# A change to a kernel

A Trainium2 kernel in raw Bass. Each change is traced through the code before it is run; then its result is given, and at the end why.

## The inputs

From the reference program:

~~~python
D_MODEL = 1024
BATCH = 1
SEQ = 256
DEPTH = 2
ATT_HEAD_DIM = D_MODEL // 16
FOX_HEADS = 4
MLSTM_HEADS = 4
MLSTM_HEAD_DIM = D_MODEL // 8
MOBA_HEADS = 4
FOX_W = FOX_HEADS * ATT_HEAD_DIM
MLSTM_W = MLSTM_HEADS * MLSTM_HEAD_DIM
MOBA_W = MOBA_HEADS * ATT_HEAD_DIM
MIX_W = FOX_W + MLSTM_W + MOBA_W
IN_SPLITS = [FOX_W, FOX_W, FOX_W, FOX_HEADS,
             MLSTM_W, MLSTM_W, MLSTM_W, MLSTM_HEADS, MLSTM_HEADS, MLSTM_W,
             MOBA_W, MOBA_W, MOBA_W]
IN_W = sum(IN_SPLITS)
ROPE_DIM = ATT_HEAD_DIM // 4
ROPE_THETA = 500000.0
Q_BLOCK = 128
MLSTM_CHUNK = 128
CONV_WIDTH = 4
MOBA_BLOCK = 256
MOBA_TOPK = 3
N_GROUPS = 4
EXPERTS_PER_GROUP = 8
N_EXPERTS = N_GROUPS * EXPERTS_PER_GROUP
EXPERT_TOPK = 2
D_EXPERT = 512
MOE_BLOCK = 128
ALPHA = (2 * DEPTH) ** 0.25
BETA = (8 * DEPTH) ** -0.25
EPS = 1e-5
kernel_name = 'hymba_fox_mlstm_moba_hmoe_deepnorm'
_drawn_inputs = setup_inputs
def setup_inputs(seed: int = 0) -> dict:
    key = jax.random.key(seed)
    ks = jax.random.split(key, 24)
    nrm = lambda k, shape, scale: jax.random.normal(k, shape, jnp.float32) * scale
    L, D = DEPTH, D_MODEL
    return {
        'x': nrm(ks[0], (BATCH, SEQ, D), 1.0),
        'positions': jnp.broadcast_to(jnp.arange(SEQ, dtype=jnp.int32)[None, :], (BATCH, SEQ)),
        'w_in': nrm(ks[1], (L, D, IN_W), D ** -0.5),
        'b_fox_f': 1.0 + nrm(ks[2], (L, FOX_HEADS), 0.1),
        'b_mlstm_i': nrm(ks[3], (L, MLSTM_HEADS), 0.1),
        'b_mlstm_f': 3.0 + nrm(ks[4], (L, MLSTM_HEADS), 0.5),
        'conv_w': nrm(ks[5], (L, CONV_WIDTH, 2 * MLSTM_W), CONV_WIDTH ** -0.5),
        'g_fox': 1.0 + nrm(ks[6], (L, FOX_W), 0.1),
        'g_mlstm': 1.0 + nrm(ks[7], (L, MLSTM_W), 0.1),
        'g_moba': 1.0 + nrm(ks[8], (L, MOBA_W), 0.1),
        'w_out': nrm(ks[9], (L, MIX_W, D), MIX_W ** -0.5 * BETA),
        'ln1_g': 1.0 + nrm(ks[10], (L, D), 0.1),
        'ln1_b': nrm(ks[11], (L, D), 0.02),
        'w_grp': nrm(ks[12], (L, D, N_GROUPS), D ** -0.5),
        'b_grp': nrm(ks[13], (L, N_GROUPS), 0.01),
        'w_exp_router': nrm(ks[14], (L, D, N_GROUPS, EXPERTS_PER_GROUP), D ** -0.5),
        'b_exp_router': nrm(ks[15], (L, N_GROUPS, EXPERTS_PER_GROUP), 0.01),
        'w_gate': nrm(ks[16], (L, N_EXPERTS, D, D_EXPERT), D ** -0.5),
        'w_up': nrm(ks[17], (L, N_EXPERTS, D, D_EXPERT), D ** -0.5),
        'w_down': nrm(ks[18], (L, N_EXPERTS, D_EXPERT, D), D_EXPERT ** -0.5 * BETA),
        'ln2_g': 1.0 + nrm(ks[19], (L, D), 0.1),
        'ln2_b': nrm(ks[20], (L, D), 0.02),
    }
def setup_inputs(seed=0):
    import zlib
    import numpy as np
    out = dict(_drawn_inputs(seed))
    spreads = {}
    factors = {'b_fox_f': 3.953, 'b_mlstm_i': 64.0, 'b_grp': 39.542, 'b_exp_router': 15.067}
    for name, (base, spread) in spreads.items():
        noise = np.random.default_rng([zlib.crc32(name.encode()), seed]).standard_normal(out[name].shape)
        drawn = base * np.exp(spread * noise) if base else spread * noise
        out[name] = jnp.asarray(drawn.astype(out[name].dtype))
    for name, factor in factors.items():
        out[name] = (out[name] * factor).astype(out[name].dtype)
    return out
~~~

## The kernel

This version passes the check below. Parts that the changes do not touch are left out, as marked.

~~~python
from contextlib import ExitStack
import math
import concourse.bass as bass
from concourse import mybir
ALU = mybir.AluOpType
ACT = mybir.ActivationFunctionType
F32 = mybir.dt.float32
BF16 = mybir.dt.bfloat16
I32 = mybir.dt.int32
AXX = mybir.AxisListType.X
P = 128
SEQ, D, DEPTH = 256, 1024, 2
TT = SEQ // P
KT = D // P
FH, FD = 4, 64
MH, MD = 4, 128
CONV = 4
ROPE_HALF = 8
NG, EG, NE, DE = 4, 8, 32, 512
# ... lines 20 to 25 stand in the diff
BIG = 1e30
# ... lines 27 to 33 stand in the diff
ACT_READ = [1, 2, 3, 4, 4, 4, 5, 6]
PAR_DMAS = 15
GCOL, LN1, LN2, PRM = 32, 40, 56, 72
class Steps:
    def __init__(self, eng, sem, base):
        self.eng, self.sem, self.base, self.n = eng, sem, base, 0
    def __call__(self, ins):
        self.n += 1
        ins.then_inc(self.sem, 1)
        self.eng.wait_ge(self.sem, self.base + self.n)
# ... lines 44 to 53 left out
def load_at(i):
    r, what = divmod(i, 3)
    return ((r + 1, "gate"), (r, "down"), (r + 1, "up"))[what]
# ... lines 57 to 66 left out
        for part in range(4):
# ... lines 68 to 81 left out
def build(nc, A, out):
    ctx = ExitStack()
    with ctx:
        def sb(name, shape, dt=F32):
# ... lines 86 to 104 stand in the diff
        rowsel = sb("rowsel", [3 * 8, 8], BF16)
        ident = sb("ident", [P, P])
# ... lines 107 to 119 stand in the diff
        ge = sb("ge", [P, 2, KT])
        pos_i = sb("pos_i", [P, TT], I32)
# ... lines 122 to 124 left out
        kk = sb("kk", [P, TT, ROPE_HALF])
        ang_s = sb("ang_s", [P, TT, ROPE_HALF])
# ... lines 127 to 144 stand in the diff
        em = sb("em", [P, 4, 2])
        mhalf = sb("mhalf", [P, TT])
        ms = sb("ms", [P, TT, HEADS])
        bns = sb("bns", [P, TT, 2, 6])
# ... lines 149 to 155 stand in the diff
        d4 = sb("d4", [P, TT, NG])
# ... lines 157 to 216 stand in the diff
        consts_ready = sem("consts_ready")
# ... lines 218 to 226 left out
        proj = sem("proj")
# ... lines 228 to 235 left out
        p_tr, pt_ready, pv_done, o_read = sem("p_tr"), sem("pt_ready"), sem("pv_done"), sem("o_read")
        y_gated, squared, y_ready = sem("y_gated"), sem("squared"), sem("y_ready")
# ... lines 238 to 242 left out
        masks_ready, counts, cnt_ready = sem("masks_ready"), sem("counts"), sem("cnt_ready")
# ... lines 244 to 249 stand in the diff
        low_used, last_half = sem("low_used"), sem("last_half")
        combined, silued, h_ready, h_tr, hT_ready = sem("combined"), sem("silued"), sem("h_ready"), sem("h_tr"), sem("hT_ready")
        wt_ready, y_dve, y_act = sem("wt_ready"), sem("y_dve"), sem("y_act")
        acc_done = sem("acc_done")
        out_sem = sem("out_sem")
        dve_held, act_held, pe_held, pool_held = sem("dve_held"), sem("act_held"), sem("pe_held"), sem("pool_held")
        block = ctx.enter_context(nc.Block())
        def bc(ap, shape):
            return ap.to_broadcast(shape)
        def slot(s, n=CH):
            return ring[:, s, 0:KT * n].rearrange("p (k n) -> p k n", k=KT)
        @block.sync
        def _(sp):
            with nc.allow_non_contiguous_dma(reason="256 positions"):
                sp.dma_start(pos_i[:, :], A["positions"][0].rearrange("(t p) -> p t", p=P)).then_inc(pos_in, 16)
            sp.dma_start(x[:, :, :], A["x"][0].rearrange("(t p) d -> p t d", p=P)).then_inc(x_in, 16)
            def load_chunk(l, c):
                s = slot(SLOT_OF[c])
                if c >= 8:
                    src = A["w_out"][l].rearrange("(k p) n -> p k n", k=KT)[:, :, (c - 8) * CH:(c - 7) * CH]
                    sp.dma_start(s[:, :, :], src).then_inc(chunk_in[c], 16)
                    return
                at = 0
                for a, b in COLS[c]:
                    src = A["w_in"][l].rearrange("(k p) n -> p k n", k=KT)[:, :, a:b]
                    sp.dma_start(s[:, :, at:at + b - a], src).then_inc(chunk_in[c], 16)
                    at += b - a
            def load_pair(l, u, part, e):
                w = {"gate": "w_gate", "up": "w_up", "down": "w_down"}[part]
                for q in range(2):
                    rows = slice(e[q], e[q] + 1) if isinstance(e[q], int) else bass.ds(e[q], 1)
                    src = A[w][l].rearrange("e (p k) n -> e p (k n)", p=P)[rows]
# ... lines 282 to 291 stand in the diff
            sp.wait_ge(par_issued, 1)
            done = 0
# ... lines 294 to 333 stand in the diff
                sp.wait_ge(x_done[tt], 1)
                sp.dma_start(out[0].rearrange("(t p) d -> t p d", p=P)[tt], x[:, tt, :]).then_inc(out_sem, 16)
            sp.wait_ge(out_sem, 16 * TT)
        @block.gpsimd
        def _(pool):
# ... lines 339 to 344 left out
            st(g.affine_select(out=ident[:, :], in_=ident[:, :], compare_op=ALU.not_equal, fill=1.0,
                               base=0, pattern=[[-1, P]], channel_multiplier=1))
            g.tensor_copy(identb[:, :], ident[:, :]).then_inc(ident_ready, 1)
# ... lines 348 to 369 stand in the diff
            g.affine_select(out=tri65[:, 0:NE], in_=tri65[:, 0:NE], compare_op=ALU.is_gt, fill=0.0,
                            base=0, pattern=[[1, NE]], channel_multiplier=-1)
            for i in range(2):
                st(g.affine_select(out=rowsel[:, :], in_=rowsel[:, :], compare_op=ALU.not_equal, fill=1.0,
                                   base=-8 * i, pattern=[[-1, 8]], channel_multiplier=1))
            g.affine_select(out=rowsel[:, :], in_=rowsel[:, :], compare_op=ALU.not_equal, fill=1.0,
# ... lines 376 to 382 stand in the diff
                st = Steps(pool, pool_step, l * POOL_LAYER_STEPS)
# ... lines 384 to 397 left out
                def powers(n, of, to):
                    pool.wait_ge(var_ready, 6 * l + n + 1)
                    g.tensor_tensor(to, of, bc(mhalf[:, 0:1], of.shape) if len(of.shape) == 2 else
                                    bc(mhalf[:, :].unsqueeze(2), of.shape), ALU.pow).then_inc(rstd_ready, 1)
                def pick(r, dynamic, only=range(2)):
# ... lines 403 to 406 left out
                    last.then_inc(xg_ready, 1)
                def pick_rows():
                    pool.wait_ge(windows_ready, l + 1)
                    pool.wait_ge(tail_zero, l + 1)
                    pool.wait_ge(xs_dve, KT // 2 * (l + 1))
                    pool.wait_ge(xs_act, KT // 2 * (l + 1))
                    pool.sem_inc(pool_held, 1)
                    pick(0, None, (1,))
# ... lines 415 to 423 stand in the diff
                            pool.sem_inc(pool_held, 1)
                            pick(b, r + b)
                powers(0, ms[:, :, 0:2 * FH], ms[:, :, 0:2 * FH])
                powers(1, ms[:, :, 2 * FH:HEADS], ms[:, :, 2 * FH:HEADS])
                for q in range(2):
# ... lines 429 to 434 stand in the diff
                        pick_rows()
# ... lines 436 to 439 left out
        def _(act):
# ... lines 441 to 453 left out
            for l in range(DEPTH):
                st = Steps(act, act_step, l * ACT_LAYER_STEPS)
                evac_tr(l, 0)
                with nc.allow_non_contiguous_dma(reason="small parameters"):
                    act.dma_start(prm[0:GCOL, :], A["conv_w"][bass.ds(l, 1)].rearrange("a j (c p) -> (a j c) p", p=P)).then_inc(par_in, 16)
                    for i, n in enumerate(("b_fox_f", "b_mlstm_i", "b_mlstm_f")):
                        act.dma_start(bias12[:, 4 * i:4 * i + 4], A[n][bass.ds(l, 1)].to_broadcast([P, 4])).then_inc(par_in, 16)
                    for n, lo, hi in (("g_fox", GCOL, GCOL + 2), ("g_mlstm", GCOL + 2, GCOL + 6), ("g_moba", GCOL + 6, LN1),
                                      ("ln1_g", LN1, LN1 + 8), ("ln1_b", LN1 + 8, LN2), ("ln2_g", LN2, LN2 + 8), ("ln2_b", LN2 + 8, PRM)):
                        act.dma_start(prm[lo:hi, :], A[n][bass.ds(l, 1)].rearrange("a (k p) -> (a k) p", p=P)).then_inc(par_in, 16)
                    for i, n in enumerate(("ln1_g", "ln1_b")):
                        act.dma_start(ge[:, i, :], A[n][bass.ds(l, 1)].rearrange("a (p k) -> (a p) k", k=KT)).then_inc(par_in, 16)
                    act.dma_start(rb36[:, 0:NG], A["b_grp"][bass.ds(l, 1)].to_broadcast([P, NG])).then_inc(par_in, 16)
# ... lines 467 to 528 left out
                for what, n, part in mixer_order():
# ... lines 530 to 537 left out
                    elif what == "ropek":
                        act.wait_ge(rope_tr, 2 * l + 2)
                        a.activation(kb[:, :, :].rearrange("p c t -> p (c t)"), ps[7][:, :], ACT.Copy).then_inc(kb_ready, 1)
# ... lines 541 to 545 left out
                last.then_inc(squared, 1)
# ... lines 547 to 564 left out
                for k in range(1, KT, 2):
                    act.wait_ge(gathered, KT * l + k + 1)
                    a.activation(xs[:, k, 0:2 * SEQ], ps[4 + k % 4][:, :], ACT.Identity, bias=ge[:, 1, k:k + 1],
# ... lines 568 to 575 stand in the diff
                act.wait_ge(rows_ps, 2 * l + 2)
                a.activation(wrow.rearrange("p k t -> p (k t)"), ps[7][:, :], ACT.Copy).then_inc(rows_act, 1)
                with act.Fori(0, pairs - 1) as i:
                    n = act.snap(done + i)
                    act.wait_ge(gate_used, n + 2)
                    act.wait_ge(h_ready, n + 1)
                    a.activation(sil, ps[4][:, :], ACT.Silu).then_inc(silued, 1)
                    act.wait_ge(down_used, n + 1)
                    a.activation(ym[:, CH:2 * CH], ps[7][:, :], ACT.Copy).then_inc(y_act, 1)
                end = act.snap(done + pairs)
                act.wait_ge(down_used, end)
                a.activation(ym[:, CH:2 * CH], ps[7][:, :], ACT.Copy).then_inc(y_act, 1)
# ... lines 588 to 590 left out
        def _(dve):
            d = nc.vector
            st = Steps(dve, dve_setup, 0)
            for i in range(2):
                d.memset(cw[:, LN2 + KT * i:LN2 + KT * (i + 1)], 1.0 - i).then_inc(ln_unit, 1)
# ... lines 596 to 624 left out
            for l in range(DEPTH):
# ... lines 626 to 789 left out
                d.tensor_tensor(d4[:, :, :], lg[:, :, 0:NG], bc(gmx[:, :, :], [P, TT, NG]), ALU.subtract).then_inc(gdiff, 1)
# ... lines 791 to 808 left out
                d.tensor_tensor(mall[:, :, :], oh[:, 0], oh[:, 1], ALU.add).then_inc(masks_ready, 1)
# ... lines 810 to 812 left out
                d.tensor_copy(cnts[:, :], cnt).then_inc(cnt_ready, 1)
                st(d.tensor_scalar(novt[:, :], cnt, float(SLOTS), None, ALU.is_gt))
                st(d.scalar_tensor_tensor(novt[:, :], cnt, 2.0 * SLOTS, novt[:, :], ALU.is_gt, ALU.add))
                d.scalar_tensor_tensor(novt[:, :], cnt, 3.0 * SLOTS, novt[:, :], ALU.is_gt, ALU.add).then_inc(novt_ready, 1)
                dve.wait_ge(starts_ps, l + 1)
                rank = ps[5][:, 0:TT * NE].rearrange("p (t e) -> p t e", t=TT)
                def by_choice(of):
                    return of.unsqueeze(1).unsqueeze(1).to_broadcast([P, 2, TT, NE])
                d.tensor_copy(tabw[:, NE + EXTRA:NE + EXTRA + 1], total[:, :])
                d.tensor_copy(tabw[:, 0:NE], ps[6][0:1, 0:NE]).then_inc(windows_ready, 1)
                st(d.tensor_copy(starts[:, 0:NE], ps[6][:, 0:NE]))
                st(d.tensor_tensor(dall[:, :, :], rank, bc(starts[:, 0:NE].unsqueeze(1), [P, TT, NE]), ALU.add))
                for k in range(2):
                    last = d.tensor_tensor(sel[:, k], oh[:, k], dall[:, :, :], ALU.mult)
                st(last)
# ... lines 828 to 833 stand in the diff
                for tt in range(TT):
                    last = d.scalar_tensor_tensor(hot[:, tt, :], iota_f[:, :], dsort[:, 1, tt, :], hot[:, tt, :],
                                                  ALU.is_equal, ALU.add)
                last.then_inc(hot_ready, 1)
                def rows_in(k):
                    dve.wait_ge(gathered, KT * l + k + 1)
# ... lines 840 to 846 left out
                st(d.tensor_reduce(first[:, :, :, :], sel[:, :, :, :], AXX, ALU.add))
                rows_in(0)
                st(d.tensor_tensor(dst[:, :, :, :], dsort[:, :, :, :], first[:, :, :, :], ALU.subtract))
                for k in range(2):
# ... lines 851 to 857 stand in the diff
                    last = d.tensor_tensor(sel[:, k], oh[:, k], bc(base_e[:, :].unsqueeze(1), [P, TT, NE]), ALU.mult)
                st(last)
                st(d.tensor_reduce(first[:, :, :, :], sel[:, :, :, :], AXX, ALU.add))
# ... lines 861 to 867 left out
                st(d.tensor_tensor(wgt[:, 1], wgt[:, 0], ex[:, :, :], ALU.mult))
# ... lines 869 to 894 stand in the diff
                d.tensor_copy(pcur[:, :], pcol[:, :])
                dve.wait_ge(rows_ps, 2 * l + 1)
                d.tensor_copy(drow.rearrange("p k t -> p (k t)"), ps[6][:, :]).then_inc(rows_dve, 1)
                dve.wait_ge(rows_dve, l + 1)
# ... lines 899 to 906 stand in the diff
                    dve.wait_ge(up_used, n + 1)
                    dve.wait_ge(silued, n + 1)
                    d.tensor_tensor(hid, sil, ps[5][:, :], ALU.mult).then_inc(h_ready, 1)
                    dve.wait_ge(h_tr, n + 1)
                    d.tensor_copy(hT.rearrange("p k s -> p (k s)"), ps[5][:, :]).then_inc(hT_ready, 1)
# ... lines 912 to 914 left out
                    d.tensor_tensor(wt, wt, w2, ALU.add).then_inc(wt_ready, 1)
                    sp_(d.tensor_scalar(pcur[:, :], pcur[:, :], float(2 * SLOTS), None, ALU.add))
                    dve.wait_ge(low_used, n + 1)
                    d.tensor_copy(ym[:, 0:CH], ps[6][:, :]).then_inc(y_dve, 1)
                    assert sp_.n == DVE_PAIR_STEPS, sp_.n
                layer_norm(1, lambda tt, half: dve.wait_ge(acc_done, 4 * l + 2 * half + tt + 1))
                assert st.n == DVE_LAYER_STEPS, st.n
            dve.wait_ge(ln_in, 32)
            for tt in range(TT):
                dve.wait_ge(normed, 4 * DEPTH + tt + 1)
# ... lines 925 to 928 left out
        def _(pe):
# ... lines 930 to 946 left out
            for l in range(DEPTH):
# ... lines 948 to 1095 left out
                for tt in range(TT):
                    for k in range(KT):
                        last = t.matmul(ps[5][:, tt * 64:tt * 64 + NG + NE], xT[:, k, tt * P:(tt + 1) * P], wr[:, k, :],
                                        start=(k == 0), stop=(k == KT - 1))
                last.then_inc(logits, 1)
                residual(0)
                keep_warm(4, WARM_CHOOSE)
# ... lines 1103 to 1110 stand in the diff
                pe.wait_ge(novt_ready, l + 1)
                t.matmul(ps[7][:, 0:2 * NE + 1], novt[:, :], tri65[:, :], start=True, stop=True).then_inc(over_ps, 1)
# ... lines 1113 to 1115 left out
                for k in range(KT):
                    if k >= 4:
                        pe.wait_ge((xs_dve, xs_act)[k % 2], KT // 2 * l + k // 2 - 1)
# ... lines 1119 to 1121 left out
                    last.then_inc(gathered, 1)
# ... lines 1123 to 1128 left out
                def combine_last(n):
                    pe.wait_ge(wt_ready, n + l + 1)
                    for half, made in ((0, y_dve), (1, y_act)):
                        pe.wait_ge(made, n + l + 1)
                        for tt in range(TT):
# ... lines 1134 to 1145 stand in the diff
                    for f in range(FT):
                        last = t.transpose(ps[5][:, f * P:(f + 1) * P], hid[:, f:DE:FT], ident[:, :])
                    last.then_inc(h_tr, 1)
                def add_rows(n):
                    pe.wait_ge(y_dve, n + l + 1)
                    pe.wait_ge(y_act, n + l + 1)
                    pe.wait_ge(wt_ready, n + l + 1)
                    combine()
                def down(n, i, final=False):
                    pe.wait_ge(hT_ready, n + 1)
                    for half in range(2):
                        if half == 1 and final:
# ... lines 1158 to 1169 stand in the diff
                    pe.wait_ge(xg_ready, n + 2)
                    pe.wait_ge(silued, n + 1)
                    spread(4, i, rows).then_inc(gate_used, 1)
                    turn(n)
# ... lines 1174 to 1189 stand in the diff
                    for k in range(2):
                        for tt in range(TT):
# ... lines 1192 to 1218 stand in the diff
def kernel(**inputs):
# ... lines 1220 to 1233 left out
~~~

## The check

Each version is built for the chip and then run in the instruction-level simulator with its race detector on. The run must end, and the outputs must be finite and agree with the reference within bounds. A version can fail by a data race, a semaphore race, a deadlock, NaN or inf, wrong values, a read of memory that it has not written, or a refusal by the build. The simulator fills memory that was never written with NaN and refuses most reads of bytes that still belong to an earlier tile.

## Change 1, to the kernel above

~~~diff
--- before.py
+++ after.py
@@ -20,6 +20,8 @@
 FT = DE // P
 SLOTS = 64
 EXTRA = 8
+FIRST, BODY, UNITS = 5, 10, 5
+ENTRIES = NE + 2 * BODY
 WIDE = 2 * SEQ + SLOTS
 ALPHA = (2 * DEPTH) ** 0.25
 EPS = 1e-5
@@ -27,7 +29,8 @@
 CH = 512
 NCHUNK = 10
 HEADS = 2 * FH + MH
-SLOT_OF = [0, 1, 2, 3, 4, 5, 6, 7, 6, 7]
+SLOT_OF = [6, 7, 0, 1, 2, 3, 4, 5, 6, 7]
+GROUPS, DONE, PAIRS, FINAL = ENTRIES, ENTRIES + 1, ENTRIES + 2, ENTRIES + 3
 COLS = [[(0, 512)], [(512, 772), (2308, 2316)], [(2828, 3340)], [(3340, 3596)], [(772, 1284)],
         [(1284, 1796)], [(1796, 2308)], [(2316, 2828)]]
 DVE_READ = [1, 2, 3, 4, 5, 6, 7, 7]
@@ -86,19 +89,24 @@
             return ctx.enter_context(nc.sbuf_tensor(name, shape, dt))
         def sem(name):
             return ctx.enter_context(nc.semaphore(name))
-        ring = sb("ring", [P, 8, KT * CH])
+        ring = sb("ring", [P, 2 * UNITS, KT * CH])
         x = sb("xres", [P, TT, D])
-        arena = sb("arena", [P, 5120])
-        bufa = arena[:, 0:2048]
-        bufe = arena[:, 2048:3072]
+        xf = x[:, :, :].rearrange("p t d -> p (t d)")
+        arena = sb("arena", [P, KT * WIDE])
         bufb = sb("bufb", [P, 2048])
-        bufc = sb("bufc", [P, 2048])
-        bufd = sb("bufd", [P, 1024])
-        qf, kf, qb, kb = (arena[:, 3072 + 512 * i:3584 + 512 * i].rearrange("p (c t) -> p c t", c=FH // 2)
+        bufh = sb("bufh", [P, 1024])
+        bufr = sb("bufr", [P, 1024])
+        lent = ring[:, 8:10, :].rearrange("p s n -> p (s n)")
+        bufc = lent[:, 0:2048]
+        qf, kf, qb, kb = (lent[:, 2048 + 512 * i:2560 + 512 * i].rearrange("p (c t) -> p c t", c=FH // 2)
                           for i in range(4))
-        Pm = sb("Pm", [P, 2, 3 * P])
-        Wm = sb("Wm", [P, 3 * P])
-        catT = sb("catT", [3 * 8, SEQ], BF16)
+        bufe = lent[:, 4096:5120]
+        Pm = lent[:, 5120:5888].rearrange("p (b n) -> p b n", b=2)
+        Wm = lent[:, 5888:6272]
+        bufd = lent[:, 6272:7296]
+        junk = lent[:, 7296:7808].rearrange("p (i t d) -> p i t d", i=4, t=TT)
+        prm = lent[0:PRM, 7808:7936]
+        catT = lent[0:3 * 8, 7952:8080].bitcast(BF16)
         gate8 = sb("gate8", [P, TT, 8])
         rest8 = sb("rest8", [P, TT, 8])
         gpad = sb("gpad", [P, TT, 3 * 8], BF16)
@@ -107,13 +115,11 @@
         identb = sb("identb", [P, P], BF16)
         maskb = sb("maskb", [P, P], BF16)
         tri_incl = sb("tri_incl", [P, P])
-        tri_strict = sb("tri_strict", [P, P])
         alpha_i = sb("alpha_i", [P, P])
-        iota_f = sb("iota_f", [P, 2 * SEQ])
+        iota_e = sb("iota_e", [P, NE])
         desc = sb("desc", [P, NE])
         base_e = sb("base_e", [P, NE])
         tri65 = sb("tri65", [NE, 2 * NE + 1])
-        iot8 = sb("iot8", [1, EXTRA * NE])
         pcol_i = sb("pcol_i", [P, 1], I32)
         pcol = sb("pcol", [P, 1])
         ones = sb("ones", [P, 1])
@@ -127,18 +133,16 @@
         ang_c = sb("ang_c", [P, TT, ROPE_HALF])
         cos = sb("cos", [P, TT, ROPE_HALF])
         sin = sb("sin", [P, TT, ROPE_HALF])
-        prm = sb("prm", [PRM, P])
         cw = sb("cw", [P, PRM])
-        bias12 = sb("bias12", [P, 12])
+        bias12 = lent[:, 7936:7948]
         rb36 = sb("rb36", [P, 36])
-        wr = sb("wr", [P, KT, NG + NE])
-        junk = sb("junk", [P, 4, TT, FD])
+        wr = bufh[:, 0:KT * (NG + NE)].rearrange("p (k e) -> p k e", k=KT)
         junk_m = bufc[:, 0:1024].rearrange("p (t n) -> p t n", t=TT)
-        z12 = sb("z12", [P, TT, 12])
-        az = sb("az", [P, TT, 8])
-        mn = sb("mn", [P, TT, 8])
-        ls = sb("ls", [P, TT, 8])
-        bcum = sb("bcum", [P, TT, 4])
+        z12 = bufr[:, 716:740].rearrange("p (t n) -> p t n", t=TT)
+        az = bufr[:, 740:756].rearrange("p (t n) -> p t n", t=TT)
+        mn = bufr[:, 756:772].rearrange("p (t n) -> p t n", t=TT)
+        ls = bufr[:, 772:788].rearrange("p (t n) -> p t n", t=TT)
+        bcum = bufr[:, 788:796].rearrange("p (t n) -> p t n", t=TT)
         nmx = sb("nmx", [P, 4, 2])
         stat = sb("stat", [P, 4, 2])
         rinv = sb("rinv", [P, 4, 2])
@@ -149,7 +153,7 @@
         mv = sb("mv", [P, TT, 2])
         rstd = sb("rstd", [P, TT])
         nmr = sb("nmr", [P, TT])
-        lg = sb("lg", [P, TT, 36])
+        lg = bufr[:, 0:72].rearrange("p (t n) -> p t n", t=TT)
         r1 = sb("r1", [P, TT, 1])
         g4 = sb("g4", [P, TT, NG])
         e4 = sb("e4", [P, TT, NG])
@@ -157,60 +161,61 @@
         s4 = sb("s4", [P, TT, 1])
         gmx = sb("gmx", [P, TT, 1])
         v12 = sb("v12", [P, 2, TT, 1])
-        emk = sb("emk", [P, TT, NE])
-        eq = sb("eq", [P, TT, NE])
-        oh = sb("oh", [P, 2, TT, NE])
-        mall = sb("mall", [P, TT, NE])
+        emk = bufr[:, 72:136].rearrange("p (t n) -> p t n", t=TT)
+        eq = bufr[:, 136:200].rearrange("p (t n) -> p t n", t=TT)
+        oh = bufr[:, 328:456].rearrange("p (i t n) -> p i t n", i=2, t=TT)
+        mall = bufr[:, 200:264].rearrange("p (t n) -> p t n", t=TT)
         dd = sb("dd", [P, TT, 1])
         ex = sb("ex", [P, TT, 1])
         wgt = sb("wgt", [P, 2, TT, 1])
         dst = sb("dst", [P, 2, TT, 1])
-        novt = Wm[0:NE, 2 * P:3 * P]
-        cnts = Wm[0:NE, P:2 * P]
-        starts = sb("starts", [P, 3 * NE + 1])
-        delta = sb("delta", [P, NE])
-        dall = sb("dall", [P, TT, NE])
-        sel = sb("sel", [P, 2, TT, NE])
+        novt = bufb[0:NE, P:2 * P]
+        cnts = bufb[0:NE, 0:P]
+        starts = bufr[:, 584:681]
+        delta = bufr[:, 684:716]
+        dall = bufr[:, 264:328].rearrange("p (t n) -> p t n", t=TT)
+        sel = bufr[:, 456:584].rearrange("p (i t n) -> p i t n", i=2, t=TT)
         dsort = sb("dsort", [P, 2, TT, 1])
         first = sb("first", [P, 2, TT, 1])
         beyond = sb("beyond", [P, 2, TT, 1])
         wst = sb("wst", [1, NE])
         tabx = sb("tabx", [1, EXTRA])
-        tabw = sb("tabw", [1, NE + EXTRA + 1], I32)
+        tabw = sb("tabw", [1, ENTRIES + 1], I32)
         pcur = sb("pcur", [P, 1])
-        tabf = sb("tabf", [1, 48])
-        tabi = sb("tabi", [1, 48], I32)
+        tabf = sb("tabf", [1, ENTRIES + 4])
+        tabi = sb("tabi", [1, ENTRIES + 4], I32)
         total = sb("total", [1, 1])
-        xT = bufa[:, :].rearrange("p (k t) -> p k t", k=KT)
+        xT = arena[:, 0:2048].rearrange("p (k t) -> p k t", k=KT)
         y = x[:, :, :]
         lnp = ring[:, 0, 0:2 * D].rearrange("p (i n) -> p i n", i=2)
         v = bufb[:, :].rearrange("p (t n) -> p t n", t=TT)
         yT = bufb[:, :].rearrange("p (k t) -> p k t", k=KT)
         drow = bufb[:, 0:512].rearrange("p (k t) -> p k t", k=2)
         wrow = bufb[:, 512:1024].rearrange("p (k t) -> p k t", k=2)
-        sil = bufb[:, 1024:1536]
-        hid = bufb[:, 1536:2048]
+        sil = xf[:, 0:512]
+        hid = xf[:, 512:1024]
+        ym = xf[:, 1024:2048]
+        iota_f = bufb[:, 1024:1536]
+        iota_fi = bufb[:, 1536:2048].bitcast(I32)
         qkm = bufc[:, :].rearrange("p (c t) -> p c t", c=8)
-        hot = bufc[:, 0:1024].rearrange("p (t s) -> p t s", t=TT)
+        hot = bufh[:, 0:1024].rearrange("p (t s) -> p t s", t=TT)
         xs = arena[:, 0:KT * WIDE].rearrange("p (k s) -> p k s", k=KT)
         xg = [[piece.rearrange("p (k s) -> p k s", k=KT) for piece in two] for two in
-              ((bufc[:, 0:512], bufc[:, 512:1024]), (arena[:, 4608:5120], Pm.rearrange("p b n -> p (b n)")[:, 256:768]))]
-        ym = bufc[:, 1024:2048]
+              ((bufb[:, 1024:1536], bufb[:, 1536:2048]), (bufh[:, 0:512], bufh[:, 512:1024]))]
         sg = bufd[:, :].rearrange("p (t n) -> p t n", t=TT)
-        hT = bufd[:, 0:512].rearrange("p (k s) -> p k s", k=FT)
-        wt = bufd[:, 768:1024]
+        hT = bufr[:, 0:512].rearrange("p (k s) -> p k s", k=FT)
+        wt = bufr[:, 512:768]
+        w2 = bufr[:, 768:1024]
         bqk = bufd[:, :].rearrange("p (t n) -> p t n", t=TT)
         PT = bufe[:, 0:768].rearrange("p (b n) -> p b n", b=2)
         rt = bufe[:, 768:1024].rearrange("p (i h d) -> p i h d", i=4, h=8)
-        cmp8 = Wm[0:1, 0:EXTRA * NE].rearrange("p (b e) -> p b e", b=EXTRA)
-        iota_i = bufc[:, 0:2 * SEQ].bitcast(I32)
+        cmp8 = bufb[0:1, 2 * P:2 * P + EXTRA * NE].rearrange("p (b e) -> p b e", b=EXTRA)
+        iota_i = bufc[:, 0:NE].bitcast(I32)
         desc_i = bufc[:, 512:512 + NE].bitcast(I32)
-        iot8_i = bufc[0:1, 1024:1024 + EXTRA * NE].bitcast(I32)
-        w2 = Pm[:, 0, 0:SEQ]
         ps = [ctx.enter_context(nc.psum_tensor(f"ps{i}", [P, 512], F32)) for i in range(8)]
         x_in, pos_in = sem("x_in"), sem("pos_in")
         chunk_in = [sem(f"chunk_in{c}") for c in range(NCHUNK)]
-        expert_in = [sem(f"expert_in{u}") for u in range(4)]
+        expert_in = [sem(f"expert_in{u}") for u in range(UNITS)]
         par_issued = sem("par_issued")
         par_in, wr_in, ln_in, ln_unit = sem("par_in"), sem("wr_in"), sem("ln_in"), sem("ln_unit")
         inv_ready, ident_ready = sem("inv_ready"), sem("ident_ready")
@@ -244,6 +249,7 @@
         novt_ready, starts_ps, over_ps = sem("novt_ready"), sem("starts_ps"), sem("over_ps")
         dst_ready, rows_ps, rows_dve, rows_act = sem("dst_ready"), sem("rows_ps"), sem("rows_dve"), sem("rows_act")
         table_ready = sem("table_ready")
+        iota_int, iota_ready = sem("iota_int"), sem("iota_ready")
         windows_ready, hot_ready, tail_zero = sem("windows_ready"), sem("hot_ready"), sem("tail_zero")
         gathered, xs_dve, xs_act, xg_ready = sem("gathered"), sem("xs_dve"), sem("xs_act"), sem("xg_ready")
         gate_used, up_used, down_used = sem("gate_used"), sem("up_used"), sem("down_used")
@@ -282,10 +288,10 @@
                     sp.dma_start(ring[:, 2 * u + q, :],
                                  src.rearrange("a p n -> (a p) n")).then_inc(expert_in[u], 16)
             def load_last(l, e):
-                for half, landed in ((0, expert_in[3]), (1, last_half)):
+                for half, landed in ((0, expert_in[2]), (1, last_half)):
                     for q in range(2):
                         src = A["w_down"][l].rearrange("e (p f) n -> e p f n", p=P)[bass.ds(e[q], 1)]
-                        sp.dma_start(ring[:, 6 + q, :].rearrange("p (f n) -> p f n", f=FT)[:, :, half * CH:(half + 1) * CH],
+                        sp.dma_start(ring[:, 4 + q, :].rearrange("p (f n) -> p f n", f=FT)[:, :, half * CH:(half + 1) * CH],
                                      src.rearrange("a p f n -> (a p) f n")[:, :, half * CH:(half + 1) * CH]).then_inc(landed, 16)
             load_chunk(0, 0)
             load_chunk(0, 1)
@@ -294,40 +300,45 @@
             for l in range(DEPTH):
                 for c in range(0 if l else 2, 8):
                     if l > 0:
-                        used, n = ((gate_used, done), (down_used, done_but_1), (up_used, done), (down_used, done))[c // 2]
+                        used, n = ((up_used, done_but_1), (down_used, done_but_1), (up_used, done), (down_used, done))[c // 2]
                         sp.wait_ge(used, n)
                     load_chunk(l, c)
+                for c in (8, 9):
+                    sp.wait_ge(proj, NCHUNK * l + c - 7)
+                    load_chunk(l, c)
                 for u, (part, e) in enumerate((("gate", (0, 1)), ("up", (0, 1)), ("gate", (2, 3)))):
-                    sp.wait_ge(proj, NCHUNK * l + 2 * u + 2)
+                    sp.wait_ge(proj, NCHUNK * l + 2 * u + 4)
                     load_pair(l, u, part, e)
-                for c in (8, 9):
-                    sp.wait_ge(proj, NCHUNK * l + c - 1)
-                    load_chunk(l, c)
+                sp.wait_ge(squared, 9 * (l + 1))
+                sp.wait_ge(pv_done, HEADS * (l + 1))
+                load_pair(l, 4, "up", (2, 3))
                 sp.wait_ge(proj, NCHUNK * l + 10)
                 load_pair(l, 3, "down", (0, 1))
-                sp.wait_ge(table_ready, l + 1)
-                groups = sp.value_load(tabi[0:1, 40:41], min_val=NE // 8, max_val=(NE + EXTRA) // 8)
-                def load_group(r0, count):
-                    for i in range(3, 3 + count):
-                        r, part = load_at(i)
-                        if (i, count) == (9, 7):
-                            r, part = 3, "down"
+                def load_next(i, r0=None):
+                    r, part = load_at(i)
+                    e = (2 * r, 2 * r + 1)
+                    old, freed = load_at(i - UNITS) if i > 3 else (0, "gate")
+                    n = done + old + 1
+                    if r0 is not None:
                         e = [sp.value_load(tabi[0:1, bass.ds(2 * r0 + 2 * r + q, 1)], min_val=0, max_val=NE - 1)
                              for q in range(2)]
-                        before, freed = load_at(i - 4) if i > 3 else (0, "up")
-                        sp.wait_ge({"gate": gate_used, "up": up_used, "down": down_used}[freed], done + r0 + before + 1)
-                        if (i, count) == (9, 7):
-                            load_last(l, e)
-                        else:
-                            load_pair(l, (i + 2) % 4, part, e)
-                sp.wait_ge(gate_used, done + 1)
-                load_pair(l, 0, "up", (2, 3))
-                with sp.Fori(0, groups - 1) as i:
-                    load_group(4 * i, 12)
-                last = sp.value_load(tabi[0:1, 43:44], min_val=NE // 2 - 4, max_val=(NE + EXTRA) // 2 - 4)
-                load_group(last, 7)
-                done_but_1, done = sp.snap(done + last + 3), sp.snap(done + last + 4)
-            sp.wait_ge(gate_used, done)
+                        n = n + r0
+                    sp.wait_ge({"gate": gate_used, "up": up_used, "down": down_used}[freed], n)
+                    load_pair(l, (i + 2) % UNITS, part, e)
+                for i in range(3, 3 * FIRST):
+                    load_next(i)
+                sp.wait_ge(table_ready, l + 1)
+                groups = sp.value_load(tabi[0:1, GROUPS:GROUPS + 1], min_val=1, max_val=2)
+                with sp.Fori(0, groups) as i:
+                    r0 = sp.snap(BODY * i)
+                    for i in range(3 * FIRST, 3 * (FIRST + BODY)):
+                        load_next(i, r0)
+                final = sp.value_load(tabi[0:1, FINAL:FINAL + 1], min_val=FIRST + BODY, max_val=FIRST + 2 * BODY)
+                e = [sp.value_load(tabi[0:1, bass.ds(2 * final + q, 1)], min_val=0, max_val=NE - 1) for q in range(2)]
+                sp.wait_ge(down_used, done + final - 1)
+                load_last(l, e)
+                done_but_1, done = sp.snap(done + final), sp.snap(done + final + 1)
+            sp.wait_ge(down_used, done_but_1)
             for i, name in enumerate(("ln2_g", "ln2_b")):
                 sp.dma_start(lnp[:, i, :], A[name][DEPTH - 1:DEPTH].to_broadcast([P, D])).then_inc(ln_in, 16)
             for tt in range(TT):
@@ -348,22 +359,19 @@
             g.memset(mhalf[:, :], -0.5).then_inc(normed, 1)
             g.memset(ones[:, :], 1.0).then_inc(normed, 1)
             g.memset(tri_incl[:, :], 1.0)
-            g.memset(tri_strict[:, :], 1.0)
+            g.memset(tabw[:, :], 0.0)
+            g.memset(tabf[:, :], float(NE - 1))
             g.memset(maskb[:, :], 0.0)
             g.memset(tri65[:, :], 1.0)
             g.memset(rowsel[:, :], 0.0)
             g.memset(total[:, :], 0.0)
-            g.iota(iota_i[:, :], pattern=[[1, 2 * SEQ]], base=0, channel_multiplier=0)
+            g.iota(iota_i[:, :], pattern=[[1, NE]], base=0, channel_multiplier=0)
             g.iota(desc_i[:, :], pattern=[[-1, NE]], base=NE, channel_multiplier=0)
-            g.iota(iot8_i[:, :], pattern=[[1, EXTRA], [0, NE]], base=0, channel_multiplier=0)
-            st(g.iota(pcol_i[:, :], pattern=[[0, 1]], base=0, channel_multiplier=1))
-            g.tensor_copy(iota_f[:, :], iota_i[:, :])
+            st(g.iota(pcol_i[:, :], pattern=[[0, 1]], base=1, channel_multiplier=1))
+            g.tensor_copy(iota_e[:, :], iota_i[:, :])
             g.tensor_copy(desc[:, :], desc_i[:, :])
-            g.tensor_copy(iot8[:, :], iot8_i[:, :])
             g.tensor_copy(pcol[:, :], pcol_i[:, :])
             g.affine_select(out=tri_incl[:, :], in_=tri_incl[:, :], compare_op=ALU.is_ge, fill=0.0,
-                            base=0, pattern=[[1, P]], channel_multiplier=-1)
-            g.affine_select(out=tri_strict[:, :], in_=tri_strict[:, :], compare_op=ALU.is_gt, fill=0.0,
                             base=0, pattern=[[1, P]], channel_multiplier=-1)
             g.affine_select(out=maskb[:, :], in_=maskb[:, :], compare_op=ALU.is_ge, fill=-BIG,
                             base=0, pattern=[[-1, P]], channel_multiplier=1)
@@ -376,7 +384,7 @@
                             base=-16, pattern=[[-1, 8]], channel_multiplier=1)
             st(g.affine_select(out=tri65[:, NE:2 * NE], in_=tri65[:, NE:2 * NE], compare_op=ALU.is_ge, fill=0.0,
                                base=0, pattern=[[1, NE]], channel_multiplier=-1))
-            g.tensor_scalar(base_e[:, :], iota_f[:, 0:NE], float(SLOTS), None, ALU.mult)
+            g.tensor_scalar(base_e[:, :], iota_e[:, :], float(SLOTS), None, ALU.mult)
             g.tensor_scalar(alpha_i[:, :], ident[:, :], ALPHA, None, ALU.mult).then_inc(consts_ready, 1)
             pool.wait_ge(trig, 2)
             for l in range(DEPTH):
@@ -415,9 +423,9 @@
                     pick(1, None)
                     pool.wait_ge(table_ready, l + 1)
                     pool.sem_inc(pool_held, 1)
-                    groups = pool.value_load(tabi[0:1, 40:41], min_val=NE // 8, max_val=(NE + EXTRA) // 8)
-                    done = pool.value_load(tabi[0:1, 41:42], min_val=0, max_val=DEPTH * (NE + EXTRA) // 2)
-                    with pool.Fori(0, 2 * groups - 1) as i:
+                    groups = pool.value_load(tabi[0:1, GROUPS:GROUPS + 1], min_val=1, max_val=2)
+                    done = pool.value_load(tabi[0:1, DONE:DONE + 1], min_val=0, max_val=DEPTH * ENTRIES // 2)
+                    with pool.Fori(0, FIRST * groups + 2) as i:
                         r = pool.snap(2 * i + 2)
                         for b in range(2):
                             pool.wait_ge(up_used, done + 2 * i + (b + 1))
@@ -429,6 +437,10 @@
                     for tt in range(TT):
                         powers(2 + 2 * q + tt, mv[:, tt, 1:2], rstd[:, tt:tt + 1])
                     if q == 0:
+                        pool.wait_ge(proj, NCHUNK * (l + 1))
+                        g.iota(iota_fi, pattern=[[1, 2 * SEQ]], base=1, channel_multiplier=0).then_inc(iota_int, 1)
+                        pool.wait_ge(iota_int, l + 1)
+                        g.tensor_copy(iota_f, iota_fi).then_inc(iota_ready, 1)
                         pool.wait_ge(gathered, KT * l + 1)
                         pool.sem_inc(pool_held, 1)
                         g.memset(xs[:, :, 2 * SEQ:WIDE], 0.0).then_inc(tail_zero, 1)
@@ -568,8 +580,8 @@
                                  scale=ge[:, 0, k:k + 1]).then_inc(xs_act, 1)
                 act.wait_ge(table_ready, l + 1)
                 act.sem_inc(act_held, 1)
-                pairs = act.value_load(tabi[0:1, 42:43], min_val=NE // 2, max_val=(NE + EXTRA) // 2)
-                done = act.value_load(tabi[0:1, 41:42], min_val=0, max_val=DEPTH * (NE + EXTRA) // 2)
+                pairs = act.value_load(tabi[0:1, PAIRS:PAIRS + 1], min_val=NE // 2, max_val=ENTRIES // 2)
+                done = act.value_load(tabi[0:1, DONE:DONE + 1], min_val=0, max_val=DEPTH * ENTRIES // 2)
                 first_pair = act.snap(done + 1)
                 act.wait_ge(gate_used, first_pair)
                 a.activation(sil, ps[4][:, :], ACT.Silu).then_inc(silued, 1)
@@ -828,6 +840,7 @@
                 st(d.tensor_reduce(dsort[:, :, :, :], sel[:, :, :, :], AXX, ALU.add))
                 dve.wait_ge(over_ps, l + 1)
                 d.tensor_copy(starts[:, NE:3 * NE + 1], ps[7][:, 0:2 * NE + 1])
+                dve.wait_ge(iota_ready, l + 1)
                 for tt in range(TT):
                     last = d.tensor_scalar(hot[:, tt, :], iota_f[:, :], dsort[:, 0, tt, :], None, ALU.is_equal)
                 st(last)
@@ -851,7 +864,7 @@
                     last = d.tensor_tensor(sel[:, k], oh[:, k], bc(delta[:, :].unsqueeze(1), [P, TT, NE]), ALU.mult)
                 st(last)
                 st(d.tensor_reduce(beyond[:, :, :, :], sel[:, :, :, :], AXX, ALU.add))
-                st(d.scalar_tensor_tensor(beyond[:, :, :, :], dst[:, :, :, :], float(SLOTS), beyond[:, :, :, :], ALU.is_ge, ALU.mult))
+                st(d.scalar_tensor_tensor(beyond[:, :, :, :], dst[:, :, :, :], float(SLOTS + 1), beyond[:, :, :, :], ALU.is_ge, ALU.mult))
                 rows_in(2)
                 st(d.tensor_tensor(dst[:, :, :, :], dst[:, :, :, :], beyond[:, :, :, :], ALU.add))
                 for k in range(2):
@@ -869,26 +882,25 @@
                 d.tensor_tensor(dst[:, :, :, :], dst[:, :, :, :], first[:, :, :, :], ALU.add).then_inc(dst_ready, 1)
                 rows_in(6)
                 st(d.tensor_tensor(cmp8[:, :, :], bc(starts[0:1, 2 * NE:3 * NE].unsqueeze(1), [1, EXTRA, NE]),
-                                   iot8[:, :].rearrange("p (b e) -> p b e", b=EXTRA), ALU.is_le))
+                                   bc(iota_e[0:1, 0:EXTRA].unsqueeze(2), [1, EXTRA, NE]), ALU.is_le))
                 st(d.tensor_reduce(tabf[:, NE:NE + EXTRA], cmp8[:, :, :], AXX, ALU.add))
                 st(d.tensor_scalar(tabf[:, NE:NE + EXTRA], tabf[:, NE:NE + EXTRA], float(NE - 1), None, ALU.min))
                 st(d.scalar_tensor_tensor(wst[:, :], starts[0:1, NE:2 * NE], -float(SLOTS), starts[0:1, 0:NE], ALU.mult, ALU.add))
                 for b in range(EXTRA):
-                    last = d.tensor_scalar(cmp8[:, b, :], iota_f[0:1, 0:NE], tabf[:, NE + b:NE + b + 1], None, ALU.is_equal)
+                    last = d.tensor_scalar(cmp8[:, b, :], iota_e[0:1, :], tabf[:, NE + b:NE + b + 1], None, ALU.is_equal)
                 st(last)
                 st(d.tensor_tensor(cmp8[:, :, :], cmp8[:, :, :], bc(wst[:, :].unsqueeze(1), [1, EXTRA, NE]), ALU.mult))
                 st(d.tensor_reduce(tabx[:, :], cmp8[:, :, :], AXX, ALU.add))
                 st(d.tensor_tensor(tabx[:, :], tabx[:, :], base_e[0:1, 1:1 + EXTRA], ALU.add))
                 d.tensor_scalar(tabw[:, NE:NE + EXTRA], tabx[:, :], 0.0, float(2 * SEQ), ALU.max, ALU.min)
-                d.tensor_copy(tabf[:, 0:NE], iota_f[0:1, 0:NE])
-                d.tensor_copy(tabf[:, 44:45], total[:, :])
-                d.tensor_scalar(tabf[:, 41:42], total[:, :], 4.0, None, ALU.mult)
-                st(d.tensor_scalar(tabf[:, 40:41], starts[0:1, 3 * NE:3 * NE + 1], 0.0, float(NE // 8), ALU.is_gt, ALU.add))
-                d.tensor_scalar(tabf[:, 43:44], tabf[:, 40:41], 4.0, -4.0, ALU.mult, ALU.add)
-                d.tensor_scalar(tabf[:, 45:46], tabf[:, 40:41], -1.0, None, ALU.add)
-                st(d.tensor_scalar(tabf[:, 42:43], tabf[:, 40:41], 4.0, None, ALU.mult))
-                d.tensor_tensor(total[:, :], total[:, :], tabf[:, 40:41], ALU.add)
-                d.tensor_copy(tabi[:, 0:46], tabf[:, 0:46]).then_inc(table_ready, 1)
+                d.tensor_copy(tabf[:, 0:NE], iota_e[0:1, :])
+                d.tensor_scalar(tabf[:, DONE:DONE + 1], total[:, :], float(BODY), float(NE // 2 * l), ALU.mult, ALU.add)
+                st(d.tensor_scalar(tabf[:, GROUPS:GROUPS + 1], starts[0:1, 3 * NE:3 * NE + 1], 0.0, 1.0, ALU.is_gt, ALU.add))
+                d.tensor_scalar(tabf[:, PAIRS:PAIRS + 1], tabf[:, GROUPS:GROUPS + 1], float(BODY), float(FIRST + 1), ALU.mult, ALU.add)
+                st(d.tensor_scalar(tabf[:, FINAL:FINAL + 1], tabf[:, GROUPS:GROUPS + 1], float(BODY), float(FIRST), ALU.mult, ALU.add))
+                d.scalar_tensor_tensor(total[:, :], tabf[:, GROUPS:GROUPS + 1], -1.0, total[:, :], ALU.add, ALU.add)
+                d.tensor_copy(tabi[:, 0:FINAL + 1], tabf[:, 0:FINAL + 1]).then_inc(table_ready, 1)
+                dve.wait_ge(gathered, KT * (l + 1))
                 d.memset(wt, 0.0).then_inc(wt_ready, 1)
                 d.memset(ym[:, 0:CH], 0.0).then_inc(y_dve, 1)
                 d.memset(ym[:, CH:2 * CH], 0.0).then_inc(y_act, 1)
@@ -899,8 +911,8 @@
                 dve.wait_ge(rows_act, l + 1)
                 dve.wait_ge(table_ready, l + 1)
                 dve.sem_inc(dve_held, 1)
-                pairs = dve.value_load(tabi[0:1, 42:43], min_val=NE // 2, max_val=(NE + EXTRA) // 2)
-                done = dve.value_load(tabi[0:1, 41:42], min_val=0, max_val=DEPTH * (NE + EXTRA) // 2)
+                pairs = dve.value_load(tabi[0:1, PAIRS:PAIRS + 1], min_val=NE // 2, max_val=ENTRIES // 2)
+                done = dve.value_load(tabi[0:1, DONE:DONE + 1], min_val=0, max_val=DEPTH * ENTRIES // 2)
                 with dve.Fori(0, pairs) as i:
                     n = dve.snap(done + i)
                     sp_ = Steps(dve, dve_pair, n * DVE_PAIR_STEPS)
@@ -1103,8 +1115,8 @@
                 pe.wait_ge(masks_ready, l + 1)
                 t.matmul(ps[4][0:NE, 0:P], mall[:, 0, :], bc(ones[:, :], [P, P]), start=True, stop=False)
                 t.matmul(ps[4][0:NE, 0:P], mall[:, 1, :], bc(ones[:, :], [P, P]), start=False, stop=True).then_inc(counts, 1)
-                t.matmul(ps[5][:, 0:NE], tri_strict[:, :], mall[:, 0, :], start=True, stop=True)
-                t.matmul(ps[5][:, NE:2 * NE], tri_strict[:, :], mall[:, 1, :], start=True, stop=False)
+                t.matmul(ps[5][:, 0:NE], tri_incl[:, :], mall[:, 0, :], start=True, stop=True)
+                t.matmul(ps[5][:, NE:2 * NE], tri_incl[:, :], mall[:, 1, :], start=True, stop=False)
                 t.matmul(ps[5][:, NE:2 * NE], bc(ones[:, :], [P, P]), mall[:, 0, :], start=False, stop=True).then_inc(counts, 1)
                 pe.wait_ge(cnt_ready, l + 1)
                 t.matmul(ps[6][:, 0:NE], cnts[:, :], tri65[:, 0:NE], start=True, stop=True).then_inc(starts_ps, 1)
@@ -1134,12 +1146,12 @@
                             t.matmul(ps[2 * half + tt][:, :], wt[:, tt * P:(tt + 1) * P], ym[:, half * CH:(half + 1) * CH],
                                      start=False, stop=True).then_inc(acc_done, 1)
                 def arrived(gg, i):
-                    pe.wait_ge(expert_in[i % 4], gg * 96 + 32 * (i // 4 + 1))
+                    pe.wait_ge(expert_in[i % UNITS], gg * 192 + 32 * (i // UNITS + 1 + l * (9 + (i % UNITS < 3))))
                 def spread(bank, i, rows):
                     for k in range(KT):
                         for q in range(2):
                             last = t.matmul(ps[bank][64 * q:64 * q + 64, :], rows[q][:, k, 0:SLOTS],
-                                            slot(2 * (i % 4) + q)[:, k, :], start=(k == 0), stop=(k == KT - 1))
+                                            slot(2 * (i % UNITS) + q)[:, k, :], start=(k == 0), stop=(k == KT - 1))
                     return last
                 def turn(n):
                     pe.wait_ge(h_ready, n + 1)
@@ -1158,12 +1170,12 @@
                             pe.wait_ge(last_half, 32 * (l + 1))
                         for f in range(FT):
                             for q in range(2):
-                                w = ring[:, 2 * (i % 4) + q, :].rearrange("p (f n) -> p f n", f=FT)
+                                w = ring[:, 2 * (i % UNITS) + q, :].rearrange("p (f n) -> p f n", f=FT)
                                 last = t.matmul(ps[6 + half][64 * q:64 * q + 64, :], hT[:, f, 64 * q:64 * q + 64],
                                                 w[:, f, half * CH:(half + 1) * CH], start=(f == 0), stop=(f == FT - 1))
                         last.then_inc((low_used, down_used)[half], 1)
-                def pair(gg, rr, before_last=False):
-                    n = pe.snap(4 * gg + rr)
+                def pair(gg, rr):
+                    n = pe.snap(BODY * gg + (NE // 2 * l + rr))
                     i = 2 + 3 * rr
                     rows = xg[(rr + 1) % 2]
                     arrived(gg, i)
@@ -1174,16 +1186,14 @@
                     add_rows(n)
                     arrived(gg, i + 1)
                     down(n, i + 1)
-                    if before_last:
-                        add_rows(n + 1)
                     arrived(gg, i + 2)
                     spread(5, i + 2, rows).then_inc(up_used, 1)
                 pe.wait_ge(windows_ready, l + 1)
                 pe.sem_inc(pe_held, 1)
                 first_rows = [xs, xg[0][1]]
-                groups_before = pe.value_load(tabw[0:1, NE + EXTRA:NE + EXTRA + 1], min_val=0, max_val=DEPTH * (NE + EXTRA) // 8)
-                arrived(groups_before, 0)
-                pe.wait_ge(xg_ready, 4 * groups_before + 1)
+                over = pe.value_load(tabw[0:1, ENTRIES:ENTRIES + 1], min_val=0, max_val=DEPTH)
+                arrived(over, 0)
+                pe.wait_ge(xg_ready, pe.snap(BODY * over + (NE // 2 * l + 1)))
                 spread(4, 0, first_rows).then_inc(gate_used, 1)
                 pe.wait_ge(dst_ready, l + 1)
                 for bank, col in ((6, dst), (7, wgt)):
@@ -1192,27 +1202,26 @@
                             last = t.matmul(ps[bank][:, k * SEQ + tt * P:k * SEQ + (tt + 1) * P], bc(col[:, k, tt, :], [P, P]),
                                             ident[:, :], start=True, stop=True)
                     last.then_inc(rows_ps, 1)
-                arrived(groups_before, 1)
+                arrived(over, 1)
                 spread(5, 1, first_rows).then_inc(up_used, 1)
-                pe.wait_ge(table_ready, l + 1)
-                pe.sem_inc(pe_held, 1)
-                groups = pe.value_load(tabi[0:1, 40:41], min_val=NE // 8, max_val=(NE + EXTRA) // 8)
                 pe.wait_ge(rows_dve, l + 1)
                 pe.wait_ge(rows_act, l + 1)
                 pe.sem_inc(pe_held, 1)
-                with pe.Fori(0, groups - 1) as g:
-                    gg = pe.snap(groups_before + g)
-                    for rr in range(4):
+                for rr in range(FIRST):
+                    pair(over, rr)
+                pe.wait_ge(table_ready, l + 1)
+                pe.sem_inc(pe_held, 1)
+                groups = pe.value_load(tabi[0:1, GROUPS:GROUPS + 1], min_val=1, max_val=2)
+                with pe.Fori(0, groups) as g:
+                    gg = pe.snap(over + g)
+                    for rr in range(FIRST, FIRST + BODY):
                         pair(gg, rr)
-                rest = pe.value_load(tabi[0:1, 45:46], min_val=NE // 8 - 1, max_val=(NE + EXTRA) // 8 - 1)
-                gg = pe.snap(groups_before + rest)
-                for rr in range(3):
-                    pair(gg, rr, rr == 2)
-                n = pe.snap(4 * gg + 3)
+                gg = pe.snap(over + groups)
+                n = pe.snap(BODY * gg + (NE // 2 * l + FIRST))
                 turn(n)
-                arrived(gg, 11)
-                down(n, 11, True)
-                combine_last(pe.snap(4 * gg + 4))
+                arrived(gg, 3 * FIRST + 2)
+                down(n, 3 * FIRST + 2, True)
+                combine_last(pe.snap(BODY * gg + (NE // 2 * l + FIRST + 1)))
 _INS = ['x', 'positions', 'w_in', 'b_fox_f', 'b_mlstm_i', 'b_mlstm_f', 'conv_w', 'g_fox', 'g_mlstm', 'g_moba',
         'w_out', 'ln1_g', 'ln1_b', 'w_grp', 'b_grp', 'w_exp_router', 'b_exp_router', 'w_gate', 'w_up', 'w_down',
         'ln2_g', 'ln2_b']
~~~

### Trace

1. The diff, in order.
 - Constants: FIRST=5, BODY=10, UNITS=5, ENTRIES=52; SLOT_OF is rotated; tabi columns become GROUPS=52, DONE=53, PAIRS=54, FINAL=55.
 - Buffers: ring grows from 8 to 10 slots. `lent` (slots 8, 9) holds attention scratch, prm, bias12 and catT. bufh and bufr are new; sil, hid and ym move to `xf`; iota_f moves to bufb; xg moves to bufb and bufh.
 - Semaphores: expert_in becomes five; iota_int and iota_ready are new.
 - SP: the loads are re-ordered, with load_next and a load_last into slots 4, 5.
 - Pool: memsets of tabw and tabf, iota based at 1, a new pick loop count, and iota_f rebuilt per layer.
 - ACT and DVE: new table columns, ranks counted from 1, and a wait on `gathered` before the ym memsets.
 - PE: tri_incl for ranks, new `arrived` arithmetic, `pair` without `before_last`, and a new tail.

2. Shapes. `lent` is 8192 columns: 2048 + 4·512 = 4096, bufe to 5120, Pm to 5888, Wm to 6272, bufd to 7296, junk 4·2·64 = 512 to 7808, prm to 7936, bias12 to 7948, catT 7952 to 8080. Nothing overlaps. bufr: lg 0–72, emk, eq, mall, dall, oh, sel 456–584, starts 584–681 (97 = 3·32+1), delta 684–716, z12 to 740, bcum to 796. All are disjoint.

3. Space. Ring growth is 2·4096·4 = 32 KiB. Removed are bufc 8 KiB, bufd 4, arena 20 replaced by 8·576·4 = 18, Pm 3, Wm 1.5, tri_strict, iota_f, junk 2, wr and others; bufh and bufr add 8. The total cannot be formed, because several tensors are undeclared in the printed lines.

4. Ranks. tri_incl counts the token itself, so ranks start at 1. iota_f has base 1, pcol base 1, and the overflow test becomes `float(SLOTS + 1)`. The three shifts agree.

5. Does the load rotation match PE's index? `load_next(i)` fills unit (i+2)%5, and PE reads index i+2. i=3: unit 0, gate of pair 2; the old occupant is load_at(3-5) = load_at(-2) by the general formula. Correction: the formula `load_at(i - UNITS) if i > 3 else (0, "gate")` special-cases i=3 to gate 0, which is unit 0's occupant. i=4 gives load_at(-1) = (0,"up"), unit 1's occupant. i=5 gives (1,"gate"), unit 2's occupant. In the loop, i=15..44 gives indices 17..46 for groups=1. load_last fills slots 4, 5 (unit 2) as index 47; unit 2's old occupant is index 42 = down of pair 13, freed at down_used done+14 = done+final-1 with final=15. All match.

6. `arrived`. With l=0, over=0, the final call has gg=1, i=17: 192 + 32·(3+1) = 320. Unit 2 gets indices 2,7,…,47, ten loads of 32 = 320. For l=1 the base is 32·10 for units 0–2 and 32·9 for units 3, 4, as 48 indices give. Each extra group adds 30 indices, six per unit, 192. Closed.

7. Pool picks. Windows 0 and 1 come first, then 2·(5·1+2) = 14 more: 16 in total, equal to PAIRS = 10+6. Two groups give 26. tabw entries past 39 hold 0 from the memset, tabf entries past 39 hold 31; those pairs match no token's position. Closed.

8. Do the moved buffers in x collide with y? ym memsets follow `dve.wait_ge(gathered, KT * (l + 1))`; sil follows gate_used, which PE issues after the gather matmuls. The residual is put in PSUM by the `residual` calls. iota_fi is written after `proj` reaches NCHUNK·(l+1), when chunks 8 and 9 have been multiplied. Closed for the printed readers.

9. Accumulation of y, pair by pair, l=0. In `pair`, `add_rows(n)` waits `y_dve >= n + l + 1`. At n=0 that is 1, the zero memset; at n=1 it is 2, pair 0's output. So add_rows(n) adds the rows of pair n-1. Middle trip n=7 adds pair 6. Pairs run rr = 0..4, then rr = 5..14 in the Fori, so the last is n=14 and it adds pair 13.

10. What adds pair 14? The old code had `if before_last: add_rows(n + 1)` after down; that block is deleted. The new tail is `turn(n)`, `arrived(gg, 3 * FIRST + 2)`, `down(n, 3 * FIRST + 2, True)`, `combine_last(...)` with n=15. `turn` holds the h_ready wait and transposes. `down` holds the hT_ready and last_half waits and the matmuls. combine_last(16) waits wt_ready, y_dve, y_act >= 17, which is pair 15's output, and issues one product per half and tt. No call combines pair 14, so experts 28 and 29 are lost in the normal 16-pair case; the 26-pair case drops pair 24, which is in the extra part.

11. Does this give wrong sums, or does something wait for the missing combine? Each pair DVE rewrites `wt` (`d.tensor_tensor(wt, wt, w2, ALU.add).then_inc(wt_ready, 1)`) before its `low_used` wait. On PE, add_rows(n) reads the previous wt after turn(n), whose h_tr is raised earlier. So h_tr does not cover that read, and low_used comes too late. A release signal from `combine()` is needed before the write; a semaphore named `combined` is declared, and `combine()` plus lines 912–914 before wt's write are left out. The Trainium skill's big-picture page says engines synchronize only through semaphores, so a kernel that passed under the race detector must have such a wait there.

12. Numbers with that wait. Pair n overwrites the wt of pair n-1, so it needs n+1 combines, the first being the zero one. By pair 15 the need is 16. The old code supplied 16: one per pair call plus the extra. The new code has 15 calls (n=0..14). DVE stops in pair 15 of layer 0, wt_ready stays at 16 (memset plus pairs 0..14), and PE's combine_last waits for 17. PE has nothing before it that combines again. SP and Pool cannot release either.

13. Weighing. Without the hidden wait, pair 14's rows would be overwritten in ym and the output would be finite but wrong. With it, which the ordering of wt requires, the machine stops before any output. Forecast: the run hangs in layer 0 at the last pair, DVE waiting for a combine that PE no longer issues; wrong values are the second possibility.

Verdict before the run: it deadlocks (chance of passing: 4 in 100).

### Result

The version failed with a data race.

~~~text
PsumBankConflict: PSUM bank conflict (core 0): PE WRITE(ps7) and the earlier Activation READ(ps7) both use PSUM bank 7, partitions 0-31, and nothing orders them: the earlier instruction is Activation instruction #150 and engine PE is only synchronized with Activation instructions through #149.
Prior Instruction I-3301 : ACT Activation wait:S[down_used]>=R[Activation_tmp_3296] out=[dt.float32@xres_set+1536:[[2048, 128], [1, 512]]] in=[dt.float32@ps7_set:[[512, 128], [1, 512]], 0, 1, 0] func=ActivationFunctionType.Copy  update:S[y_act]++1
Current Instruction I-6489 :  PE Matmult wait:S[last_half]>=32 out=[dt.float32@ps7_set:[[512, 64], [1, 512]]] in=[dt.float32@ring_set+16896:[[40960, 128], [1, 512]], dt.float32@bufr_set:[[1024, 128], [1, 64]]] start_tensor_calc=True stop_tensor_calc=False tile_size=(128, 64) tile_position=(0, 0) 
~~~

## Why change 1 failed

Another version passed the same check. Against the failing version (the hunks that bear on the fault; 3 others are left out):

~~~diff
--- before.py
+++ after.py
@@ -1219,6 +1219,7 @@
                 gg = pe.snap(over + groups)
                 n = pe.snap(BODY * gg + (NE // 2 * l + FIRST))
                 turn(n)
+                add_rows(n)
                 arrived(gg, 3 * FIRST + 2)
                 down(n, 3 * FIRST + 2, True)
                 combine_last(pe.snap(BODY * gg + (NE // 2 * l + FIRST + 1)))
~~~

The last `down` rewrites banks 6 and 7 without waiting for ACT to have read the previous pair out of bank 7. In `pair`, `add_rows(n)` stands before `down`, and its `pe.wait_ge(y_act, n + l + 1)` is that wait. For the tail, the old code supplied it by `if before_last: add_rows(n + 1)`. The change deletes those lines and goes from `turn(n)` to `down(n, 3 * FIRST + 2, True)`.

`S[last_half]>=32` puts the write in layer 0, where with 16 pairs the tail has n=15. I-3301 is likely pair 14's bank 7 copy in ACT's loop. That loop issues the next pair's Silu before this copy. So `h_ready`, which follows `silued`, orders PE after the Silu (likely #149) but not the copy (#150). DVE's bank 6 copy is covered: it precedes pair 15's `hT_ready` increment on DVE.

The added `add_rows(n)` waits for `y_act` ≥ 16, pair 14's output, and performs its combine. This cures the race and the lost addition.

The rule is the message's: same bank and partitions, nothing orders them. The Trainium skill's PSUM page makes an overlap a hardware error with wrong reads, so on a chip these two instructions can raise that error and the copy can read wrong values. Without the call no printed line adds pair 14 either; that consequence was not run.

The trace in hindsight. Step 10 found the deleted `add_rows(n + 1)` and listed the waits left in the tail, but treated the call only as an addition. It never asked what `pe.wait_ge(y_act, n + l + 1)` protects. `add_rows` was shown to hold that wait, `down` to write `ps[6 + half]`, and ACT's loop to read `ps[7]` after the next Silu. Those printed lines give the unordered pair.

Steps 11 and 12 instead built a hang on an inferred `combined` wait; the run met the bank conflict, and whether a hang would follow was not run. Step 13's verdict is therefore false, and both of its outcomes left the conflict out. The lost combine they rest on is real in the failing version and absent from the passing one.

Step 7 is also false in part: tabw entry 40 does not keep the memset's 0 in layer 1 after an overflow in layer 0, since `d.tensor_copy(tabw[:, NE + EXTRA:NE + EXTRA + 1], total[:, :])` writes it. Step 6 took `over` on trust: PE reads entry 52, which no printed line of the failing version writes after the memset, so an overflow in layer 0 would be missed.

To carry over. When a change deletes a helper call around a PSUM write, list every wait inside the helper and ask which bank's earlier reader each one covers. Check the reader engine's issue order too: here a Silu issued before the copy meant that its semaphore could not cover the copy.
